# A change to a kernel

A Trainium2 kernel in Tile for eight cores. Each change is traced through the code before it is run; then its result is given, and at the end why.

## The inputs

From the reference program:

~~~python
D_MODEL = 2048
BATCH = 1
SEQ = 256
DEPTH = 2
HEAD_DIM = 128
N_Q_HEADS = 8
N_KV_HEADS = 2
GQA_GROUP = N_Q_HEADS // N_KV_HEADS
N_MEM_HEADS = 4
MEM_TOKENS = 256
SGU_GROUPS = 4
SGU_CHUNK = 128
Q_BLOCK = 128
GRID_W = 64
ROPE_THETA = 10000.0
N_BRANCH = 3
EPS = 1e-6
D_FF = -(-8 * D_MODEL // (3 * 256)) * 256
SGU_WIDTH = SGU_GROUPS * HEAD_DIM
Q_WIDTH = N_Q_HEADS * HEAD_DIM
KV_WIDTH = N_KV_HEADS * HEAD_DIM
MEM_WIDTH = N_MEM_HEADS * HEAD_DIM
GATE_WIDTH = N_BRANCH * D_MODEL
IN_WIDTH = 2 * SGU_WIDTH + Q_WIDTH + 2 * KV_WIDTH + MEM_WIDTH + GATE_WIDTH
SPLIT_IDX = [2 * SGU_WIDTH,
             2 * SGU_WIDTH + Q_WIDTH,
             2 * SGU_WIDTH + Q_WIDTH + KV_WIDTH,
             2 * SGU_WIDTH + Q_WIDTH + 2 * KV_WIDTH,
             2 * SGU_WIDTH + Q_WIDTH + 2 * KV_WIDTH + MEM_WIDTH]
kernel_name = "hybrid_gated_sgu_gqa_memxattn_encoder"
_drawn_inputs = setup_float32
def setup_float32(seed: int = 0) -> dict:
    key = jax.random.key(0)
    ks = jax.random.split(key, 24)
    f32 = jnp.float32
    def nrm(k, shape, fan_in):
        return jax.random.normal(k, shape, f32) * (fan_in ** -0.5)
    def gain(k, shape):
        return 1.0 + 0.05 * jax.random.normal(k, shape, f32)
    L = DEPTH
    return {
        "x": jax.random.normal(ks[0], (BATCH, SEQ, D_MODEL), f32),
        "mem": jax.random.normal(ks[1], (BATCH, MEM_TOKENS, D_MODEL), f32),
        "norm_mix": gain(ks[2], (L, D_MODEL)),
        "w_in": nrm(ks[3], (L, D_MODEL, IN_WIDTH), D_MODEL),
        "gate_b": 0.01 * jax.random.normal(ks[4], (L, N_BRANCH, D_MODEL), f32),
        "sgu_norm": gain(ks[5], (L, HEAD_DIM)),
        "sgu_w": nrm(ks[6], (L, SGU_GROUPS, SGU_CHUNK, SGU_CHUNK), SGU_CHUNK),
        "sgu_b": 1.0 + 0.05 * jax.random.normal(ks[7], (L, SGU_GROUPS, SGU_CHUNK), f32),
        "q_norm": gain(ks[8], (L, HEAD_DIM)),
        "k_norm": gain(ks[9], (L, HEAD_DIM)),
        "mem_norm": gain(ks[10], (L, D_MODEL)),
        "w_mem_kv": nrm(ks[11], (L, D_MODEL, 2 * MEM_WIDTH), D_MODEL),
        "mq_norm": gain(ks[12], (L, HEAD_DIM)),
        "mk_norm": gain(ks[13], (L, HEAD_DIM)),
        "w_br_sgu": nrm(ks[14], (L, SGU_WIDTH, D_MODEL), SGU_WIDTH),
        "w_br_attn": nrm(ks[15], (L, Q_WIDTH, D_MODEL), Q_WIDTH),
        "w_br_mem": nrm(ks[16], (L, MEM_WIDTH, D_MODEL), MEM_WIDTH),
        "w_out": nrm(ks[17], (L, D_MODEL, D_MODEL), D_MODEL),
        "norm_ffn": gain(ks[18], (L, D_MODEL)),
        "w_gate_up": nrm(ks[19], (L, D_MODEL, 2 * D_FF), D_MODEL),
        "w_down": nrm(ks[20], (L, D_FF, D_MODEL), D_FF),
    }
def setup_float32(seed=0):
    import zlib
    import numpy as np
    out = dict(_drawn_inputs(seed))
    spreads = {}
    factors = {'gate_b': 8.0,
     'q_norm': 8.0,
     'k_norm': 8.0,
     'mem_norm': 8.0,
     'mq_norm': 8.0,
     'mk_norm': 8.0}
    for name, (base, spread) in spreads.items():
        noise = np.random.default_rng([zlib.crc32(name.encode()), seed]).standard_normal(out[name].shape)
        drawn = base * np.exp(spread * noise) if base else spread * noise
        out[name] = __import__('jax').numpy.asarray(drawn.astype(out[name].dtype))
    for name, factor in factors.items():
        out[name] = (out[name] * factor).astype(out[name].dtype)
    return out
def setup_inputs():
    return {k: jnp.asarray(v).astype(jnp.bfloat16) for k, v in setup_float32(0).items()}
~~~

## The kernel

This version passes the check below.

~~~python
import numpy as np
import concourse.bass as bass
from concourse import mybir
BF = mybir.dt.bfloat16
F16 = mybir.dt.float16
F32 = mybir.dt.float32
ACT = mybir.ActivationFunctionType
ALU = mybir.AluOpType
AX = mybir.AxisListType
ET = mybir.EngineType
ALL = [list(range(8))]
EPS = 1e-6
D = 2048
FS = 704
def input_shard_spec():
    a = ("core_a", "core_b", "hbm")
    return {
        "gate_b": (None, None, a),
        "norm_ffn": (None, a),
        "w_out": (None, None, a),
        "w_down": (None, a, None),
        "w_br_sgu": (None, None, a),
        "w_br_attn": (None, None, a),
        "w_br_mem": (None, None, a),
    }
def rope_consts():
    half = 64
    inv = 10000.0 ** (-np.arange(0, half, 2, dtype=np.float32) / half)
    t = np.arange(256)
    ar = (t // 64).astype(np.float32)[:, None] * inv[None, :]
    ac = (t % 64).astype(np.float32)[:, None] * inv[None, :]
    c = np.concatenate([np.cos(ar), np.cos(ar), np.cos(ac), np.cos(ac)], 1)
    s = np.concatenate([-np.sin(ar), np.sin(ar), -np.sin(ac), np.sin(ac)], 1)
    o = np.stack([c, s], 0).reshape(2, 2, 128, 128).transpose(2, 0, 1, 3)
    return np.ascontiguousarray(o.astype(np.float32))
def kernel(tc, ins, outs):
    from contextlib import ExitStack
    with ExitStack() as es:
        _body(es, tc, ins, outs)
def _body(es, tc, ins, outs):
    nc = tc.nc
    out = outs[0]
    pid = nc.partition_id()
    V, S, P, T, SP = nc.vector, nc.scalar, nc.gpsimd, nc.tensor, nc.sync
    pool = es.enter_context(tc.sbuf_pool(name="sb", bufs=1))
    wp = es.enter_context(tc.sbuf_pool(name="w", bufs=1))
    tp = es.enter_context(tc.sbuf_pool(name="tmp", bufs=2))
    pp = es.enter_context(tc.psum_pool(name="ps", bufs=8))
    def ps(shape, dt=F32):
        return pp.tile(shape, dt, name="ps", tag="ps")
    def sb(shape, dt, name, bufs=None, tag=None):
        kw = {"name": name}
        if tag:
            kw["tag"] = tag
        if bufs:
            kw["bufs"] = bufs
        return tp.tile(shape, dt, **kw)
    xg = pool.tile([128, 2, 8, 256], F16, name="xg")
    x1g = pool.tile([128, 2, 8, 256], F16, name="x1g")
    yg = pool.tile([128, 2, 8, 256], F16, name="yg")
    bg = pool.tile([128, 2, 8, 256], F16, name="bg")
    rb = [pool.tile([128, 8, 256], BF, name=f"rb{b}") for b in range(2)]
    g1 = pool.tile([128, 8, 2, 130], F16, name="g1")
    gm0 = pool.tile([128, 8, 2, 64], F32, name="gm")
    gm = [gm0, gm0]
    sg1 = pool.tile([128, 8, 2], F32, name="sg1")
    sg2 = pool.tile([128, 8, 2], F32, name="sg2")
    res = pool.tile([128, 2, 256], F32, name="res")
    ygb = yg[:].bitcast(BF)
    ident = pool.tile([128, 128], BF, name="ident")
    identh = pool.tile([128, 128], F16, name="identh")
    identf = pool.tile([128, 128], F32, name="identf")
    onesf = pool.tile([128, 128], F32, name="onesf")
    onesb = pool.tile([128, 2], BF, name="onesb")
    vecs = pool.tile([52, 128], BF, name="vecs")
    vec0 = pool.tile([16, 128], BF, name="vec0")
    vt = pool.tile([128, 68], F32, name="vt")
    rope = sb([128, 2, 2, 128], F32, "rope", bufs=1, tag="ape")
    shared = [xg[:], x1g[:], yg[:], bg[:], rb[0][:], rb[1][:], g1[:], gm0[:],
              sg1[:], sg2[:]]
    cc = es.enter_context(tc.collective(replica_groups=ALL, shared_outs=shared, sems=32))
    sem_i = [0]
    tick = pool.tile([1, 1], F32, name="tick")
    def bcast(dst, src, pattern, kind="repeat"):
        s = cc.sems[sem_i[0]]
        sem_i[0] += 1
        inc = cc.remote_dma_broadcast_einops(dst, src, remote_sem=s, **{kind: pattern})
        cc.wait_inc(s, inc, acquire=[dst])
    es.enter_context(tc.manual_schedule(engines={ET.PE, ET.SP, ET.DVE, ET.Activation, ET.Pool}))
    wq = []
    hold = []
    def sync_dep(a, b, why):
        tc.add_manual_dep(a.ins, b.ins.name,
                          mybir.DependencyInfo(mybir.DependencyClass.Sync, mybir.DependencyReason.DATA), reason=why)
    def wdma(dst, src):
        d = SP.dma_start(out=dst, in_=src)
        if len(wq) >= 3:
            sync_dep(d, wq[-3], "dma window")
        while hold:
            sync_dep(d, hold.pop(), "exchange first")
        wq.append(d)
        return d
    W = {}
    def load_small(l):
        wi = ins["w_in"][l].rearrange("(r b p) n -> p b r n", b=2, p=128)
        W["s", l] = []
        for b in range(2):
            t = wp.tile([128, 8, 384], BF, name=f"ws{b}")
            for o, c0, n in ((128, 1024, 128), (0, 0, 64), (64, 512, 64), (256, 2048, 64), (320, 2560, 64)):
                wdma(t[:, :, o:o + n], wi[:, b, :, bass.ds(pid * n + c0, n)])
            W["s", l].append(t)
    def load_mem(l):
        wm = ins["w_mem_kv"][l].rearrange("(k p) n -> p k n", p=128)
        t = wp.tile([128, 16, 128], BF, name="wm")
        wdma(t[:, :, 0:64], wm[:, :, bass.ds(pid * 64, 64)])
        wdma(t[:, :, 64:128], wm[:, :, bass.ds(pid * 64 + 512, 64)])
        W["m", l] = t
    def load_gates(l, pieces=range(6)):
        wi = ins["w_in"][l].rearrange("(r b p) n -> p b r n", b=2, p=128)
        for i in pieces:
            b, br = i // 3, i % 3
            if True:
                t = wp.tile([128, 8, 256], BF, name="wg", tag="wbig", bufs=8)
                wdma(t[:], wi[:, b, :, bass.ds(pid * 256 + 3072 + br * 2048, 256)])
                W["g", l, b, br] = t
    def load_br(l):
        t = wp.tile([128, 8, 256], BF, name="wbsm")
        wdma(t[0:64], ins["w_br_sgu"][l].rearrange("(r p) n -> p r n", p=64))
        wdma(t[64:128], ins["w_br_mem"][l].rearrange("(r p) n -> p r n", p=64))
        W["bsm", l] = t
        t = wp.tile([128, 8, 256], BF, name="wba")
        wdma(t[:], ins["w_br_attn"][l].rearrange("(r p) n -> p r n", p=128))
        W["ba", l] = t
    def load_out(l):
        wo = ins["w_out"][l].rearrange("(r b p) n -> p b r n", b=2, p=128)
        for b in range(2):
            t = wp.tile([128, 8, 256], BF, name=f"wo{b}")
            wdma(t[:], wo[:, b])
            W["o", l, b] = t
    def load_gu(l, pieces):
        wu = ins["w_gate_up"][l].rearrange("(r b p) n -> p b r n", b=2, p=128)
        for i in pieces:
            b, h = i // 4, i % 4
            if True:
                t = wp.tile([128, 2, 2, FS], BF, name="wu", tag="wbig", bufs=8)
                for ab in range(2):
                    wdma(t[:, :, ab, :], wu[:, b, 2 * h:2 * h + 2, bass.ds(pid * FS + ab * 5632, FS)])
                W["u", l, b, h] = t
    def load_down(l):
        for j in range(6):
            n = 128 if j < 5 else 64
            t = wp.tile([n, 2048], BF, name=f"wd{j}")
            wdma(t[:], ins["w_down"][l][j * 128:j * 128 + n])
            W["d", l, j] = t
    xs = [x1g[:, c].rearrange("p r t -> p (r t)").bitcast(BF) for c in range(2)]
    ms = [rb[c][:].rearrange("p r t -> p (r t)") for c in range(2)]
    xown = sb([128, 2, 256], BF, "xown", bufs=1, tag="ysb")
    xr = ins["x"].rearrange("b (c p) d -> p (b c) d", p=128)
    mr = ins["mem"].rearrange("b (c p) d -> p (b c) d", p=128)
    SP.dma_start(out=vec0[:], in_=ins["norm_mix"][0].rearrange("(k p) -> k p", p=128))
    wdma(xs[0], xr[:, 0])
    wdma(xs[1], xr[:, 1])
    S.dma_start(out=vecs[0:32], in_=ins["mem_norm"].rearrange("l (k p) -> (l k) p", p=128))
    S.dma_start(out=vecs[32:34], in_=ins["norm_mix"][1][bass.ds(pid * 256, 256)].rearrange("(k p) -> k p", p=128))
    S.dma_start(out=vecs[34:38], in_=ins["norm_ffn"].rearrange("l (k p) -> (l k) p", p=128))
    S.dma_start(out=vecs[38:50], in_=ins["gate_b"].rearrange("l x (k p) -> (l x k) p", p=128))
    S.dma_start(out=vecs[50:52], in_=ins["sgu_b"][:, bass.ds(pid // 2, 1), :].rearrange("l o p -> (l o) p"))
    rc = nc.inline_tensor(rope_consts(), name="ropeconst")
    S.dma_start(out=rope[:], in_=rc[:, :, :, :])
    gq = sb([128, 4, 2, 128], BF, "gq", bufs=1, tag="mpe")
    gsg = pool.tile([128, 2, 64], BF, name="gsg")
    for i, nm in enumerate(("q_norm", "k_norm", "mq_norm", "mk_norm")):
        P.dma_start(out=gq[:, i], in_=ins[nm][:, :].partition_broadcast(128))
    P.dma_start(out=gsg[:],
                in_=ins["sgu_norm"][:, bass.ds((pid % 2) * 64, 64)].partition_broadcast(128))
    swr = sb([128, 2, 128], BF, "swr", bufs=1, tag="vsel")
    P.dma_start(out=swr[:], in_=ins["sgu_w"][:, bass.ds(pid // 2, 1), :, :].rearrange("l o p q -> p (l o) q"))
    load_small(0)
    SP.dma_start(out=xown[:], in_=ins["x"][:, :, bass.ds(pid * 256, 256)].rearrange("b (c p) d -> p (b c) d", p=128))
    wdma(ms[0], mr[:, 0])
    wdma(ms[1], mr[:, 1])
    mhalf = pool.tile([128, 2], F32, name="mhalf")
    V.memset(mhalf[:], -0.5)
    V.memset(onesf[:], 1.0)
    V.memset(onesb[:], 1.0)
    P.memset(identf[:], 0.0)
    P.affine_select(out=identf[:], in_=identf[:], compare_op=ALU.not_equal, fill=1.0, base=0,
                    pattern=[[-1, 128]], channel_multiplier=1)
    V.tensor_copy(ident[:], identf[:])
    V.tensor_copy(identh[:], identf[:])
    mh6 = pool.tile([128, 6], F32, name="mh6")
    V.memset(mh6[:], -0.5)
    def rstd_from(dst, ss, n, m=1.0):
        w = dst.shape[-1]
        P.tensor_scalar(dst, ss, m / n, EPS * m, ALU.mult, ALU.add)
        P.tensor_tensor(dst, dst, mh6[:, 0:w], ALU.pow)
    pv0 = ps([128, 1024], BF)
    T.transpose(pv0[:, 0:16], vec0[:], ident[0:16, 0:16])
    V.tensor_copy(vt[:, 0:16], pv0[:, 0:16])
    gl = sb([128, 1], F32, "gl", bufs=1)
    def act_table(fn):
        S.activation(gl[:], mhalf[:, 0:1], fn)
    act_table(ACT.Gelu)
    junk = yg[:, 0].rearrange("p r t -> p (r t)")
    ssq = pool.tile([128, 2], F32, name="ssq")
    rs = pool.tile([128, 2], F32, name="rs")
    for c in range(2):
        S.activation(junk, xs[c], ACT.Square, accum_out=ssq[:, c:c + 1])
    rstd_from(rs[:], ssq[:], D)
    for k4 in range(4):
        t = ps([128, 4, 256], BF)
        for j in range(4):
            for c in range(2):
                T.transpose(t[:, j, c * 128:(c + 1) * 128], xs[c][:, (k4 * 4 + j) * 128:(k4 * 4 + j + 1) * 128], ident[:])
        for j in range(4):
            k = k4 * 4 + j
            if j < 3:
                V.tensor_scalar(xg[:, k % 2, k // 2, :], t[:, j, :], vt[:, k:k + 1], None, ALU.mult)
            else:
                S.activation(xg[:, k % 2, k // 2, :], t[:, j, :], ACT.Copy, scale=vt[:, k:k + 1])
    tabs = [pool.tile([128, 4, 2, 128], F16, name=f"tab{l}") for l in range(2)]
    gmm = pool.tile([128, 2, 128], F32, name="gmm")
    gsf = pool.tile([128, 2, 64], F32, name="gsf")
    swT = pool.tile([128, 2, 128], BF, name="swT")
    def late_prep():
        pv = ps([128, 1024], BF)
        T.transpose(pv[:, 0:52], vecs[:], ident[0:52, 0:52])
        V.tensor_copy(vt[:, 16:68], pv[:, 0:52])
        t = ps([128, 4, 256], BF)
        for b in range(2):
            for c in range(2):
                T.transpose(t[:, b, c * 128:(c + 1) * 128], xown[:, c, b * 128:(b + 1) * 128], ident[:])
        V.tensor_copy(res[:], t[:, 0:2, :])
        t = ps([128, 1024], BF)
        for l in range(2):
            T.transpose(t[:, l * 128:(l + 1) * 128], swr[:, l, :], ident[:])
        V.tensor_copy(swT[:], t[:, 0:256].rearrange("p (l q) -> p l q", l=2))
        rope_tabs(P, 1)
        V.tensor_scalar(gsf[:], gsg[:], 128 ** 0.5, None, ALU.mult)
        P.tensor_tensor(gmm[:], gq[:, 2], gq[:, 3], ALU.mult)
    def rope_tabs(E, l):
        tab = tabs[l]
        for i in range(2):
            g = gq[:, i, l, :]
            gb = g.unsqueeze(1).broadcast_to([128, 2, 128])
            E.tensor_tensor(tab[:, 2 * i], rope[:, 0], gb, ALU.mult)
            gv = g.rearrange("p (h s d) -> p h s d", h=2, s=2)
            for c in range(2):
                tv = tab[:, 2 * i + 1, c, :].rearrange("p (h s d) -> p h s d", h=2, s=2)
                rv = rope[:, 1, c, :].rearrange("p (h s d) -> p h s d", h=2, s=2)
                for x in range(2):
                    E.tensor_tensor(tv[:, :, x, :], rv[:, :, x, :], gv[:, :, 1 - x, :], ALU.mult)
    memT = pool.tile([128, 16, 256], BF, name="memT")
    mssq = pool.tile([128, 2], F32, name="mssq")
    rsm = pool.tile([128, 2], F32, name="rsm")
    def mem_prep():
        for k4 in range(4):
            t = ps([128, 4, 256], BF)
            for j in range(4):
                for c in range(2):
                    T.transpose(t[:, j, c * 128:(c + 1) * 128], ms[c][:, (k4 * 4 + j) * 128:(k4 * 4 + j + 1) * 128], ident[:])
            V.tensor_copy(memT[:, k4 * 4:k4 * 4 + 4, :], t[:])
    def mem_stats():
        for c in range(2):
            S.activation(junk, ms[c], ACT.Square, accum_out=mssq[:, c:c + 1])
    def mem_rstd():
        rstd_from(rsm[:], mssq[:], D)
    MK = {}
    def mem_scale(E, l, hs=(0, 1)):
        wm = W["m", l]
        for h in hs:
            k = slice(h * 8, h * 8 + 8)
            E.tensor_tensor(wm[:, k, :].bitcast(F16), wm[:, k, :],
                            vt[:, 16 + 16 * l + 8 * h:24 + 16 * l + 8 * h].unsqueeze(2).broadcast_to([128, 8, 128]), ALU.mult)
    def mem_kv(l):
        wms = W["m", l][:].bitcast(F16)
        t = ps([128, 2, 128])
        for k in range(16):
            for c in range(2):
                T.matmul(t[:, c, :], memT[:, k, c * 128:(c + 1) * 128], wms[:, k, :], start=(k == 0 and c == 0),
                         stop=(k == 15 and c == 1))
        return t
    def mem_evac(l, t):
        mks = pool.tile([128, 2, 64], F32, name="mks")
        mvo = pool.tile([128, 2, 64], F16, name=f"mvo{l}")
        for c in range(2):
            V.tensor_scalar(mks[:, c, :], t[:, c, 0:64], rsm[:, c:c + 1], None, ALU.mult)
        bcast(gm[l][:], mks[:], "R p c d -> S p R c d")
        for c in range(2):
            V.tensor_scalar(mvo[:, c, :], t[:, c, 64:128], rsm[:, c:c + 1], None, ALU.mult)
        MK[l] = mvo
    def mk_prep1(l):
        mksel = sb([128, 2, 128], F32, "mksel", bufs=1)
        V.tensor_copy(mksel[:].rearrange("p c (r d) -> p r c d", r=2), gm[l][:, bass.ds((pid // 2) * 2, 2), :, :])
        st = sb([128, 2], F32, "mkst")
        jk = sb([128, 128], BF, "jk")
        for c in range(2):
            S.activation(jk[:], mksel[:, c, :], ACT.Square, accum_out=st[:, c:c + 1])
        rstd_from(st[:], st[:], 128)
        return mksel, st
    def mk_prep2(l, mksel, st):
        mkn = sb([128, 2, 128], F32, "mkn", bufs=1)
        t = ps([128, 512], F32)
        for c in range(2):
            V.scalar_tensor_tensor(mkn[:, c, :], mksel[:, c, :], st[:, c:c + 1], gmm[:, l, :], ALU.mult, ALU.mult)
            T.transpose(t[:, c * 128:(c + 1) * 128], mkn[:, c, :], identf[:])
        mkT = sb([128, 2, 256], F16, "mkT", bufs=1)
        V.tensor_copy(mkT[:, 0, :], t[:, 0:256])
        V.tensor_tensor(mkT[:, 1, :], t[:, 0:256], mkT[:, 0, :], ALU.subtract)
        return mkT
    def make_rsbc(rs_):
        t = ps([128, 2, 128])
        for c in range(2):
            dg = sb([128, 128], F32, "dg", bufs=2)
            V.tensor_scalar(dg[:], identf[:], rs_[:, c:c + 1], None, ALU.mult)
            T.matmul(t[:, c, :], onesf[:], dg[:], start=True, stop=True)
        o = sb([128, 256], F32, "rsbc")
        S.activation(o[:], t[:].rearrange("p c t -> p (c t)"), ACT.Copy)
        return o
    def softmax_exp(scores, scale, pref):
        mx = sb([128, 2], F32, pref + "mx")
        V.reduce_max(mx[:], scores[:], axis=AX.X)
        nb = sb([128, 2], F32, pref + "nb")
        V.scalar_tensor_tensor(nb[:], mx[:], -1.0, scale, ALU.mult, ALU.mult)
        pe = sb([128, 2, 256], F16, pref + "pe", bufs=1)
        sm = sb([128, 2], F32, pref + "sm")
        for c in range(2):
            S.activation(pe[:, c, :], scores[:, c, :], ACT.Exp, bias=nb[:, c:c + 1], scale=scale[:, c:c + 1],
                         accum_out=sm[:, c:c + 1])
        return pe, sm
    def softmax_T(pe, sm, pref):
        rc_ = sb([128, 2], F32, pref + "rc")
        V.reciprocal(rc_[:], sm[:])
        dg = sb([128, 2, 128], F16, "dgs", bufs=2)
        for c in range(2):
            V.tensor_scalar(dg[:, c, :], identh[:], rc_[:, c:c + 1], None, ALU.mult)
        t = ps([128, 2, 256])
        for c in range(2):
            for kc in range(2):
                T.matmul(t[:, kc, c * 128:(c + 1) * 128], pe[:, c, kc * 128:(kc + 1) * 128], dg[:, c, :],
                         start=True, stop=True)
        pt = sb([128, 2, 256], F16, pref + "pt", bufs=1)
        S.activation(pt[:, 0, :], t[:, 0, :], ACT.Copy)
        V.tensor_copy(pt[:, 1, :], t[:, 1, :])
        return pt
    def layer(l, rs, chunk):
        tab = tabs[l]
        psg = {}
        gq_ = []
        def gate_mm(b):
            for br in range(3):
                for R in range(8):
                    for blk in range(2):
                        def f(b=b, br=br, R=R, blk=blk):
                            if br not in psg:
                                psg[br] = ps([128, 2, 256])
                            T.matmul(psg[br][:, blk, :], W["g", l, b, br][:, R, blk * 128:(blk + 1) * 128],
                                     xg[:, b, R, :], start=(b == 0 and R == 0 and blk == 0),
                                     stop=(b == 1 and R == 7 and blk == 1))
                        yield f
        def pump(n):
            for _ in range(n):
                if gq_:
                    gq_.pop(0)()
        psA = [ps([128, 384]) for _ in range(2)]
        def small(b, cols=((0, 384),), hook=None):
            for c0, c1 in cols:
                for c in range(2):
                    for R in range(8):
                        T.matmul(psA[c][:, c0:c1], xg[:, b, R, c * 128:(c + 1) * 128], W["s", l][b][:, R, c0:c1],
                                 start=(b == 0 and R == 0), stop=(b == 1 and R == 7 and c1 == 384))
                    if c == 0 and hook:
                        hook()
        r2 = lambda x: x[:].rearrange("p c (r d) -> p r c d", r=2)
        qv = lambda x: x.rearrange("p c (h s d) -> p (c h) s d", h=2, s=2)
        def rope_ops(dst, z, ti, pref):
            ra = sb([128, 2, 128], F16, "ra", bufs=2)
            rb_ = sb([128, 2, 128], F16, "rbt", bufs=2)
            V.tensor_tensor(ra[:], z[:], tab[:, ti], ALU.mult)
            for i in range(2):
                V.tensor_tensor(qv(rb_[:])[:, :, i, :], qv(z[:])[:, :, 1 - i, :], qv(tab[:, ti + 1])[:, :, i, :], ALU.mult)
            V.tensor_tensor(dst[:], ra[:], rb_[:], ALU.add)
        gq_.extend(gate_mm(0))
        gq_.extend(gate_mm(1))
        if l == 0:
            small(0)
            late_prep()
            small(1, ((0, 256), (256, 384)))
            rsb = rs
        else:
            small(0, hook=rs[0])
            rsb = rs[1]()
            pump(16)
            small(1)
            tmk = mem_kv(1)
        send = sb([128, 2, 130], F16, "send", bufs=1)
        uv = sb([128, 2, 128], F16, "uv", bufs=1)
        vss = sb([128, 2], F32, "vss", bufs=1)
        jk = sb([128, 128], BF, "jk")
        for c in range(2):
            S.activation(uv[:, c, :], psA[c][:, 0:128], ACT.Gelu, scale=rsb[:, c:c + 1])
            V.tensor_scalar(send[:, c, 0:128], psA[c][:, 256:384], rsb[:, c:c + 1], None, ALU.mult)
        for c in range(2):
            S.activation(jk[:, 0:64], uv[:, c, 64:128], ACT.Square, accum_out=vss[:, c:c + 1])
        V.tensor_copy(send[:, :, 128:129].bitcast(BF), vss[:].unsqueeze(2))
        V.tensor_tensor(send[:, :, 129:130].bitcast(BF), vss[:].unsqueeze(2), send[:, :, 128:129].bitcast(BF), ALU.subtract)
        bcast(g1[:], send[:], "R p c d -> S p R c d")
        chunk("g1")
        zq = sb([128, 2, 128], F16, "zq", bufs=1)
        qss = sb([128, 2], F32, "qss", bufs=1)
        for c in range(2):
            S.activation(zq[:, c, :], psA[c][:, 128:256], ACT.Copy, scale=rsb[:, c:c + 1])
        for c in range(2):
            S.activation(jk[:], psA[c][:, 128:256], ACT.Square, scale=rsb[:, c:c + 1], accum_out=qss[:, c:c + 1])
        qr = sb([128, 2, 128], F16, "qr", bufs=1)
        rope_ops(qr, zq, 0, "q")
        qs = sb([128, 2], F32, "qs", bufs=1)
        rstd_from(qs[:], qss[:], 128)
        if l == 0:
            mem_stats()
            mem_rstd()
        act_table(ACT.Exp)
        t = ps([128, 1024], F16)
        for c in range(2):
            T.transpose(t[:, c * 128:(c + 1) * 128], qr[:, c, :], identh[:])
        qT = sb([128, 256], F16, "qT", bufs=1)
        S.activation(qT[:], t[:, 0:256], ACT.Copy)
        rsbc = make_rsbc(rsb)
        if l == 0:
            mem_prep()
            mem_scale(V, 0, (0,))
            mem_scale(P, 0, (1,))
        else:
            mem_evac(1, tmk)
            pump(10)
        ksel = sb([128, 2, 128], F16, "ksel", bufs=1)
        vsel = sb([128, 2, 128], F16, "vsel", bufs=1)
        qsel = sb([128, 2, 128], F16, "qsel", bufs=1)
        ss6 = sb([128, 6], F32, "ss6", bufs=1)
        V.tensor_copy(r2(ksel), g1[:, bass.ds((pid // 4) * 2, 2), :, 0:64])
        V.tensor_copy(r2(qsel), g1[:, bass.ds((pid // 2) * 2, 2), :, 64:128])
        V.tensor_reduce(ss6[:, 4:6], g1[:, bass.ds((pid // 2) * 2, 2), :, 128:130].bitcast(BF).rearrange("p r c n -> p c r n"),
                        axis=AX.XY, op=ALU.add)
        for c in range(2):
            S.activation(jk[:], ksel[:, c, :], ACT.Square, accum_out=ss6[:, c:c + 1])
        rstd_from(ss6[:, 0:2], ss6[:, 0:2], 128, 128.0)
        for c in range(2):
            S.activation(jk[:], qsel[:, c, :], ACT.Square, accum_out=ss6[:, 2 + c:3 + c])
        rstd_from(ss6[:, 2:6], ss6[:, 2:6], 128, 128.0)
        P.tensor_copy(r2(vsel), g1[:, bass.ds((pid // 4) * 2 + 4, 2), :, 0:64])
        kst, mst, sst = ss6[:, 0:2], ss6[:, 2:4], ss6[:, 4:6]
        t = ps([128, 1024], F16)
        for c in range(2):
            T.transpose(t[:, c * 128:(c + 1) * 128], qsel[:, c, :], identh[:])
        mqT = sb([128, 256], F16, "mqT", bufs=1)
        S.activation(mqT[:], t[:, 0:256], ACT.Copy)
        kr = sb([128, 2, 128], F16, "kr", bufs=1)
        rope_ops(kr, ksel, 2, "k")
        if l == 1:
            pump(14)
        dk = sb([128, 2, 128], F16, "dgs", bufs=2)
        for c in range(2):
            V.tensor_scalar(dk[:, c, :], identh[:], kst[:, c:c + 1], None, ALU.mult)
        t = ps([128, 2, 128])
        for c in range(2):
            T.matmul(t[:, c, :], kr[:, c, :], dk[:, c, :], start=True, stop=True)
        kT = sb([128, 256], F16, "kT", bufs=1)
        V.tensor_copy(kT[:], t[:].rearrange("p c t -> p (c t)"))
        sc = ps([128, 2, 256])
        for c in range(2):
            T.matmul(sc[:, c, :], qT[:, c * 128:(c + 1) * 128], kT[:], start=True, stop=True)
        def mem_scores(mkT):
            smc = ps([128, 2, 256])
            for i in range(2):
                for c in range(2):
                    T.matmul(smc[:, c, :], mqT[:, c * 128:(c + 1) * 128], mkT[:, i, :], start=(c == 0 and i == 0),
                             stop=(c == 1 and i == 1))
            return softmax_exp(smc, mst, "m")
        if l == 0:
            tmk = mem_kv(0)
            pea, sma = softmax_exp(sc, qs[:], "a")
            mem_evac(0, tmk)
            pump(16)
        else:
            mkp = mk_prep1(l)
            pea, sma = softmax_exp(sc, qs[:], "a")
            pump(8)
            mkT = mk_prep2(l, *mkp)
            pump(6)
            pem, smm = mem_scores(mkT)
        vh = sb([128, 2, 64], F16, "vh", bufs=1)
        for c in range(2):
            V.scalar_tensor_tensor(vh[:, c, :], uv[:, c, 64:128], sst[:, c:c + 1], gsf[:, l, :], ALU.mult, ALU.mult)
        pump(8)
        pta = softmax_T(pea, sma, "a")
        ysb = sb([128, 2, 256], F16, "ysb", bufs=1)
        t2 = ps([128, 2, 64])
        for c in range(2):
            T.matmul(t2[:, c, :], swT[:, l, :], vh[:, c, :], start=True, stop=True)
        pump(2)
        t = ps([128, 256])
        for kc in range(2):
            T.matmul(t[:], vsel[:, kc, :], pta[:, kc, :], start=(kc == 0), stop=(kc == 1))
        S.activation(ysb[:, 0, :], t[:], ACT.Copy)
        bcast(bg[:, 0], ysb[:, 0, :], "R p t -> S p R t")
        if l == 0:
            pump(14)
            mkT = mk_prep2(l, *mk_prep1(l))
            pump(10)
            pem, smm = mem_scores(mkT)
            pump(20)
        ptm = softmax_T(pem, smm, "m")
        ysg = sb([128, 2, 64], F16, "ysg", bufs=1)
        for c in range(2):
            V.scalar_tensor_tensor(ysg[:, c, :], t2[:, c, :], vt[:, 66 + l:67 + l], uv[:, c, 0:64], ALU.add, ALU.mult)
        t = ps([128, 1024], F16)
        for c in range(2):
            T.transpose(t[0:64, c * 128:(c + 1) * 128], ysg[:, c, :], identh[:])
        V.tensor_copy(ysb[0:64, 1, :], t[0:64, 0:256])
        t = ps([128, 256])
        for kc in range(2):
            T.matmul(t[64:128, :], MK[l][:, kc, :], ptm[:, kc, :], start=(kc == 0), stop=(kc == 1))
        S.activation(ysb[64:128, 1, :], t[64:128, :], ACT.Copy)
        bcast(bg[:, 1], ysb[:, 1, :], "R p t -> S p R t")
        chunk("bg")
        pump(96)
        gt = {}
        hb = sb([128, 6], F32, "hb", bufs=1)
        V.tensor_single_scalar(hb[:], vt[:, 54 + 6 * l:60 + 6 * l], 0.5, ALU.mult)
        for br in (1, 0, 2):
            tt = sb([128, 2, 256], F16, "gtt", bufs=2)
            V.tensor_tensor(tt[:], psg[br][:], rsbc[:].unsqueeze(1).broadcast_to([128, 2, 256]), ALU.mult)
            g = sb([128, 2, 256], F16, f"gt{br}", bufs=1)
            for blk in range(2):
                S.activation(g[:, blk, :], tt[:, blk, :], ACT.Tanh, bias=hb[:, 2 * br + blk:2 * br + blk + 1], scale=0.5)
            gt[br] = g
        ysend = sb([128, 2, 256], F16, "ysend", bufs=1)
        for blk in range(2):
            pa = ps([128, 256])
            psg_ = ps([128, 256])
            pm_ = ps([128, 256])
            cs = slice(blk * 128, (blk + 1) * 128)
            for R in range(8):
                T.matmul(pa[:], W["ba", l][:, R, cs], bg[:, 0, R, :], start=(R == 0), stop=(R == 7))
            for R in range(8):
                T.matmul(psg_[:], W["bsm", l][0:64, R, cs], bg[0:64, 1, R, :], start=(R == 0), stop=(R == 7))
                T.matmul(pm_[:], W["bsm", l][64:128, R, cs], bg[64:128, 1, R, :], start=(R == 0), stop=(R == 7))
            ta = sb([128, 256], F16, "ta", bufs=6, tag="f1")
            tb = sb([128, 256], F16, "tb", bufs=6, tag="f1")
            td = sb([128, 256], F16, "td", bufs=6, tag="f1")
            V.scalar_tensor_tensor(ta[:], gt[1][:, blk, :], 1.0, pa[:], ALU.add, ALU.mult)
            V.scalar_tensor_tensor(tb[:], gt[0][:, blk, :], 1.0, psg_[:], ALU.add, ALU.mult)
            V.tensor_tensor(ta[:], ta[:], tb[:], ALU.add)
            V.scalar_tensor_tensor(td[:], gt[2][:, blk, :], 1.0, pm_[:], ALU.add, ALU.mult)
            V.tensor_tensor(ysend[:, blk, :], ta[:], td[:], ALU.add)
            bcast(yg[:, blk], ysend[:, blk, :], "R p t -> S p R t")
        chunk("yg")
        po = [ps([128, 256]) for _ in range(2)]
        x1s = sb([128, 2, 256], F16, "x1s", bufs=1, tag="xsd")
        sq = sb([128, 2, 256], BF, "sq", bufs=1, tag="sqd")
        for blk in range(2):
            for R in range(8):
                T.matmul(po[blk][:], W["o", l, 0][:, R, blk * 128:(blk + 1) * 128], yg[:, 0, R, :], start=(R == 0), stop=False)
        for blk in range(2):
            for R in range(8):
                T.matmul(po[blk][:], W["o", l, 1][:, R, blk * 128:(blk + 1) * 128], yg[:, 1, R, :], start=False, stop=(R == 7))
            V.scalar_tensor_tensor(res[:, blk, :], po[blk][:], 0.5, res[:, blk, :], ALU.mult, ALU.add)
            V.tensor_scalar(x1s[:, blk, :], res[:, blk, :], vt[:, 50 + 2 * l + blk:51 + 2 * l + blk], None, ALU.mult)
            bcast(x1g[:, blk], x1s[:, blk, :], "R p t -> S p R t")
            S.activation(sq[:, blk, :], res[:, blk, :], ACT.Square)
        chunk("x1")
        return sq
    def stat_bcast(sq, dst):
        t = ps([128, 2, 2])
        for c in range(2):
            for blk in range(2):
                T.matmul(t[:, c, 0:1], sq[:, blk, c * 128:(c + 1) * 128], onesb[:, 0:1], start=(blk == 0), stop=(blk == 1))
        st = sb([128, 2], F32, "stt")
        V.tensor_copy(st[:], t[:, :, 0])
        bcast(dst[:], st[:], "R p c -> S p R c")
    def stat_rs(src):
        r = sb([128, 2], F32, "rstot")
        V.tensor_reduce(r[:], src[:].rearrange("p r c -> p c r"), axis=AX.X, op=ALU.add)
        rstd_from(r[:], r[:], D)
        return r
    def ffn(l, sq, chunk):
        pairs = [ps([128, 2, 256]) for _ in range(5)]
        tail = ps([128, 256])
        def gu(j, b, R):
            w = W["u", l, b, R // 2][:, R % 2]
            kw = dict(start=(b == 0 and R == 0), stop=(b == 1 and R == 7))
            if j < 5:
                for ab in range(2):
                    T.matmul(pairs[j][:, ab, :], w[:, ab, j * 128:(j + 1) * 128], x1g[:, b, R, :],
                             start=(b == 0 and R == 0 and ab == 0), stop=(b == 1 and R == 7 and ab == 1))
            else:
                for ab in range(2):
                    T.matmul(tail[ab * 64:ab * 64 + 64, :], w[:, ab, 640:704], x1g[:, b, R, :], **kw)
        for h in range(4):
            for j in range(6):
                for R in range(2 * h, 2 * h + 2):
                    gu(j, 0, R)
            if h == 0:
                stat_bcast(sq, sg1)
                rs1 = stat_rs(sg1)
            if h == 2:
                rb1 = make_rsbc(rs1)
        hs = {}
        for j in (5, 0, 1, 2, 3, 4):
            for R in range(8):
                gu(j, 1, R)
            n = 128 if j < 5 else 64
            pa = pairs[j][:, 0, :] if j < 5 else tail[0:64, :]
            pb = pairs[j][:, 1, :] if j < 5 else tail[64:128, :]
            t1 = sb([128, 256], F16, "t1", bufs=6, tag="f1")
            th = sb([128, 256], F16, "th", bufs=6, tag="f1")
            t2 = sb([128, 256], F16, "t2", bufs=6, tag="f1")
            h = sb([128, 256], BF, f"h{j}", bufs=1)
            V.tensor_tensor(t1[0:n], pa, rb1[0:n], ALU.mult)
            S.activation(th[0:n], t1[0:n], ACT.Tanh, scale=0.5)
            V.scalar_tensor_tensor(t2[0:n], pb, 0.5, rb1[0:n] if j < 5 else rb1[64:128], ALU.mult, ALU.mult)
            V.scalar_tensor_tensor(t1[0:n], th[0:n], 1.0, t1[0:n], ALU.add, ALU.mult)
            (V if j >= 3 and j < 5 else P).tensor_tensor(h[0:n], t1[0:n], t2[0:n], ALU.mult)
            hs[j] = h
        x2s = sb([128, 2, 256], F16 if l == 0 else BF, "x2s", bufs=1, tag="xsd")
        sq2 = sb([128, 2, 256], BF, "sq2", bufs=1, tag="sqd")
        def down(b, Rps):
            ts = {Rp: ps([128, 2, 256]) for Rp in Rps}
            parts = [((5, 0, 1, 2, 3, 4),)] if len(Rps) == 1 else [((5, 0, 1, 2),), ((3, 4),)]
            for (js,) in parts:
                for Rp in Rps:
                    for i in range(2):
                        d0 = (4 * Rp + 2 * i + b) * 128
                        for j in js:
                            n = 128 if j < 5 else 64
                            T.matmul(ts[Rp][:, i, :], W["d", l, j][0:n, d0:d0 + 128], hs[j][0:n, :],
                                     start=(j == 5 and i == 0), stop=(j == 4 and i == 1))
                    if js[-1] == 4:
                        if Rp % 2:
                            V.tensor_copy(ygb[:, b, 2 * Rp:2 * Rp + 2, :], ts[Rp][:])
                        else:
                            S.activation(ygb[:, b, 2 * Rp:2 * Rp + 2, :], ts[Rp][:], ACT.Copy)
        def fold(b):
            if l == 0:
                t = ps([128, 256])
                for R in range(8):
                    T.matmul(t[:], ident[:], rb[b][:, R, :], start=(R == 0), stop=(R == 7))
                V.tensor_tensor(res[:, b, :], t[:], res[:, b, :], ALU.add)
                V.tensor_scalar(x2s[:, b, :], res[:, b, :], vt[:, 48 + b:49 + b], None, ALU.mult)
                bcast(xg[:, b], x2s[:, b, :], "R p t -> S p R t")
                S.activation(sq2[:, b, :], res[:, b, :], ACT.Square)
                return
            t = ps([128, 2, 128])
            for c in range(2):
                cs = slice(c * 128, (c + 1) * 128)
                T.matmul(t[:, c, :], res[:, b, cs], identf[:], start=(c == 0), stop=False)
            for c in range(2):
                cs = slice(c * 128, (c + 1) * 128)
                for R in range(8):
                    T.matmul(t[:, c, :], rb[b][:, R, cs], ident[:], start=False, stop=(R == 7 and c == 1))
            fin = x2s[:, b, :].rearrange("p (c d) -> p c d", c=2)
            V.tensor_copy(fin, t[:])
            fv = xg[:, b].bitcast(BF).rearrange("p r (c d) -> p r c d", c=2)
            bcast(fv, fin, "R p c d -> S p R c d")
            ov = out[0].rearrange("(c p) (r b d) -> b c p r d", p=128, b=2, d=128)
            for c in range(2):
                SP.dma_start(out=ov[b, c], in_=fv[:, :, c, :])
        if l == 0:
            act_table(ACT.Gelu)
        down(0, (0, 1))
        down(0, (2,))
        down(0, (3,))
        bcast(rb[0][:], ygb[:, 0], "R p S t -> S p R t", kind="rearrange")
        chunk("a0")
        for Rp in range(3):
            down(1, (Rp,))
        fold(0)
        chunk("f0")
        down(1, (3,))
        bcast(rb[1][:], ygb[:, 1], "R p S t -> S p R t", kind="rearrange")
        chunk("a1")
        fold(1)
        chunk("f1")
        return sq2
    rope_tabs(V, 0)
    def chunk0(w):
        hold.append(P.memset(tick[:], 0.0))
        if w == "g1":
            load_mem(0)
            load_gates(0)
            load_br(0)
        elif w == "bg":
            load_out(0)
            load_gu(0, [0])
        elif w == "yg":
            load_gu(0, [1])
        elif w == "x1":
            load_gu(0, range(2, 8))
            load_down(0)
            load_small(1)
            load_mem(1)
        elif w == "a0":
            mem_scale(P, 1)
            load_gates(1, [0, 1])
        elif w == "a1":
            load_gates(1, [2])
    def chunk1(w):
        hold.append(P.memset(tick[:], 0.0))
        if w == "g1":
            load_br(1)
            load_out(1)
            load_gu(1, [0, 1])
            load_down(1)
        elif w == "bg":
            load_gu(1, [2])
        elif w == "yg":
            load_gu(1, [3])
        elif w == "x1":
            load_gu(1, range(4, 8))
    sq = layer(0, rs, chunk0)
    sq2 = ffn(0, sq, chunk0)
    def stat_l1():
        stat_bcast(sq2, sg2)
        hold.append(P.memset(tick[:], 0.0))
        load_gates(1, [3, 4, 5])
    rs_l1 = (stat_l1, lambda: stat_rs(sg2))
    sq = layer(1, rs_l1, chunk1)
    ffn(1, sq, chunk1)
~~~

## The check

Each version is built for the chip and then run in the instruction-level simulator with its race detector on. The run must end, and the outputs must be finite and agree with the reference within bounds. A version can fail by a data race, a semaphore race, a deadlock, NaN or inf, wrong values, a read of memory that it has not written, or a refusal by the build. The simulator fills memory that was never written with NaN and refuses most reads of bytes that still belong to an earlier tile. Tile gives a tile its slot at its first write; tiles of one tag take their slots in the order in which the code first writes them, while other ready work may be reordered; a deadlock over slots is found when the kernel is built.

## Change 1, to the kernel above

~~~diff
--- before.py
+++ after.py
@@ -142,16 +142,23 @@
         for i in pieces:
             b, h = i // 4, i % 4
             if True:
-                t = wp.tile([128, 2, 2, FS], BF, name="wu", tag="wbig", bufs=8)
-                for ab in range(2):
-                    wdma(t[:, :, ab, :], wu[:, b, 2 * h:2 * h + 2, bass.ds(pid * FS + ab * 5632, FS)])
+                t = wp.tile([128, 2, 2 * FS], BF, name="wu", tag="wbig", bufs=8)
+                R2 = slice(2 * h, 2 * h + 2)
+                wdma(t[:, :, 0:FS], wu[:, b, R2, bass.ds(pid * FS, FS)])
+                wdma(t[:, :, FS + 64:2 * FS], wu[:, b, R2, bass.ds(pid * FS + 5632, FS - 64)])
+                SP.dma_start(out=t[:, :, FS:FS + 64], in_=wu[:, b, R2, bass.ds(pid * FS + 5632 + FS - 64, 64)])
                 W["u", l, b, h] = t
     def load_down(l):
-        for j in range(6):
-            n = 128 if j < 5 else 64
-            t = wp.tile([n, 2048], BF, name=f"wd{j}")
-            wdma(t[:], ins["w_down"][l][j * 128:j * 128 + n])
+        wd = ins["w_down"][l]
+        for j in range(5):
+            t = wp.tile([128, 2048], BF, name=f"wd{j}")
+            wdma(t[:], wd[j * 128:j * 128 + 128])
             W["d", l, j] = t
+        t = wp.tile([128, 4, 256], BF, name="wd5")
+        v = wd[640:704].rearrange("p (q i c) -> i p q c", i=2, c=256)
+        for i in range(2):
+            wdma(t[64 * i:64 * i + 64], v[i])
+        W["d", l, 5] = t
     xs = [x1g[:, c].rearrange("p r t -> p (r t)").bitcast(BF) for c in range(2)]
     ms = [rb[c][:].rearrange("p r t -> p (r t)") for c in range(2)]
     xown = sb([128, 2, 256], BF, "xown", bufs=1, tag="ysb")
@@ -266,6 +273,8 @@
     def mem_rstd():
         rstd_from(rsm[:], mssq[:], D)
     MK = {}
+    outw = []
+    MKT = {}
     def mem_scale(E, l, hs=(0, 1)):
         wm = W["m", l]
         for h in hs:
@@ -275,11 +284,10 @@
     def mem_kv(l):
         wms = W["m", l][:].bitcast(F16)
         t = ps([128, 2, 128])
-        for k in range(16):
-            for c in range(2):
-                T.matmul(t[:, c, :], memT[:, k, c * 128:(c + 1) * 128], wms[:, k, :], start=(k == 0 and c == 0),
-                         stop=(k == 15 and c == 1))
-        return t
+        def mm(k, c):
+            T.matmul(t[:, c, :], memT[:, k, c * 128:(c + 1) * 128], wms[:, k, :], start=(k == 0 and c == 0),
+                     stop=(k == 15 and c == 1))
+        return t, [lambda k=k, c=c: mm(k, c) for k in range(16) for c in range(2)]
     def mem_evac(l, t):
         mks = pool.tile([128, 2, 64], F32, name="mks")
         mvo = pool.tile([128, 2, 64], F16, name=f"mvo{l}")
@@ -343,7 +351,7 @@
         S.activation(pt[:, 0, :], t[:, 0, :], ACT.Copy)
         V.tensor_copy(pt[:, 1, :], t[:, 1, :])
         return pt
-    def layer(l, rs, chunk):
+    def layer(l, rs, chunk, filler):
         tab = tabs[l]
         psg = {}
         gq_ = []
@@ -392,7 +400,6 @@
             rsb = rs[1]()
             pump(16)
             small(1)
-            tmk = mem_kv(1)
         send = sb([128, 2, 130], F16, "send", bufs=1)
         uv = sb([128, 2, 128], F16, "uv", bufs=1)
         vss = sb([128, 2], F32, "vss", bufs=1)
@@ -430,9 +437,9 @@
             mem_prep()
             mem_scale(V, 0, (0,))
             mem_scale(P, 0, (1,))
+            tmk, mms = mem_kv(0)
         else:
-            mem_evac(1, tmk)
-            pump(10)
+            pump(16)
         ksel = sb([128, 2, 128], F16, "ksel", bufs=1)
         vsel = sb([128, 2, 128], F16, "vsel", bufs=1)
         qsel = sb([128, 2, 128], F16, "qsel", bufs=1)
@@ -458,6 +465,11 @@
         rope_ops(kr, ksel, 2, "k")
         if l == 1:
             pump(14)
+        else:
+            for f in mms:
+                f()
+            mem_evac(0, tmk)
+            chunk("mk")
         dk = sb([128, 2, 128], F16, "dgs", bufs=2)
         for c in range(2):
             V.tensor_scalar(dk[:, c, :], identh[:], kst[:, c:c + 1], None, ALU.mult)
@@ -477,17 +489,12 @@
                              stop=(c == 1 and i == 1))
             return softmax_exp(smc, mst, "m")
         if l == 0:
-            tmk = mem_kv(0)
             pea, sma = softmax_exp(sc, qs[:], "a")
-            mem_evac(0, tmk)
-            pump(16)
+            pump(20)
         else:
-            mkp = mk_prep1(l)
+            pem, smm = mem_scores(MKT[1])
             pea, sma = softmax_exp(sc, qs[:], "a")
-            pump(8)
-            mkT = mk_prep2(l, *mkp)
-            pump(6)
-            pem, smm = mem_scores(mkT)
+            pump(14)
         vh = sb([128, 2, 64], F16, "vh", bufs=1)
         for c in range(2):
             V.scalar_tensor_tensor(vh[:, c, :], uv[:, c, 64:128], sst[:, c:c + 1], gsf[:, l, :], ALU.mult, ALU.mult)
@@ -555,6 +562,7 @@
             V.tensor_tensor(ysend[:, blk, :], ta[:], td[:], ALU.add)
             bcast(yg[:, blk], ysend[:, blk, :], "R p t -> S p R t")
         chunk("yg")
+        filler(0)
         po = [ps([128, 256]) for _ in range(2)]
         x1s = sb([128, 2, 256], F16, "x1s", bufs=1, tag="xsd")
         sq = sb([128, 2, 256], BF, "sq", bufs=1, tag="sqd")
@@ -568,6 +576,7 @@
             V.tensor_scalar(x1s[:, blk, :], res[:, blk, :], vt[:, 50 + 2 * l + blk:51 + 2 * l + blk], None, ALU.mult)
             bcast(x1g[:, blk], x1s[:, blk, :], "R p t -> S p R t")
             S.activation(sq[:, blk, :], res[:, blk, :], ACT.Square)
+        filler(1)
         chunk("x1")
         return sq
     def stat_bcast(sq, dst):
@@ -583,19 +592,18 @@
         V.tensor_reduce(r[:], src[:].rearrange("p r c -> p c r"), axis=AX.X, op=ALU.add)
         rstd_from(r[:], r[:], D)
         return r
-    def ffn(l, sq, chunk):
+    def ffn(l, sq, chunk, mid):
         pairs = [ps([128, 2, 256]) for _ in range(5)]
         tail = ps([128, 256])
         def gu(j, b, R):
             w = W["u", l, b, R // 2][:, R % 2]
-            kw = dict(start=(b == 0 and R == 0), stop=(b == 1 and R == 7))
             if j < 5:
                 for ab in range(2):
-                    T.matmul(pairs[j][:, ab, :], w[:, ab, j * 128:(j + 1) * 128], x1g[:, b, R, :],
+                    c0 = ab * (FS + 64) + j * 128
+                    T.matmul(pairs[j][:, ab, :], w[:, c0:c0 + 128], x1g[:, b, R, :],
                              start=(b == 0 and R == 0 and ab == 0), stop=(b == 1 and R == 7 and ab == 1))
             else:
-                for ab in range(2):
-                    T.matmul(tail[ab * 64:ab * 64 + 64, :], w[:, ab, 640:704], x1g[:, b, R, :], **kw)
+                T.matmul(tail[:], w[:, 640:768], x1g[:, b, R, :], start=(b == 0 and R == 0), stop=(b == 1 and R == 7))
         for h in range(4):
             for j in range(6):
                 for R in range(2 * h, 2 * h + 2):
@@ -605,6 +613,7 @@
                 rs1 = stat_rs(sg1)
             if h == 2:
                 rb1 = make_rsbc(rs1)
+                mid()
         hs = {}
         for j in (5, 0, 1, 2, 3, 4):
             for R in range(8):
@@ -621,20 +630,25 @@
             V.scalar_tensor_tensor(t2[0:n], pb, 0.5, rb1[0:n] if j < 5 else rb1[64:128], ALU.mult, ALU.mult)
             V.scalar_tensor_tensor(t1[0:n], th[0:n], 1.0, t1[0:n], ALU.add, ALU.mult)
             (V if j >= 3 and j < 5 else P).tensor_tensor(h[0:n], t1[0:n], t2[0:n], ALU.mult)
+            if j == 5:
+                V.tensor_copy(h[64:128], h[0:64])
             hs[j] = h
         x2s = sb([128, 2, 256], F16 if l == 0 else BF, "x2s", bufs=1, tag="xsd")
         sq2 = sb([128, 2, 256], BF, "sq2", bufs=1, tag="sqd")
         def down(b, Rps):
             ts = {Rp: ps([128, 2, 256]) for Rp in Rps}
-            parts = [((5, 0, 1, 2, 3, 4),)] if len(Rps) == 1 else [((5, 0, 1, 2),), ((3, 4),)]
-            for (js,) in parts:
+            parts = [(0, 1, 2, 5, 3, 4)] if len(Rps) == 1 else [(0, 1, 2), (5, 3, 4)]
+            for js in parts:
                 for Rp in Rps:
-                    for i in range(2):
-                        d0 = (4 * Rp + 2 * i + b) * 128
-                        for j in js:
-                            n = 128 if j < 5 else 64
-                            T.matmul(ts[Rp][:, i, :], W["d", l, j][0:n, d0:d0 + 128], hs[j][0:n, :],
-                                     start=(j == 5 and i == 0), stop=(j == 4 and i == 1))
+                    for j in js:
+                        for i in range(2):
+                            d0 = (4 * Rp + 2 * i + b) * 128
+                            if j < 5:
+                                w, hh = W["d", l, j][:, d0:d0 + 128], hs[j][:]
+                            else:
+                                hf = slice(64 * i, 64 * i + 64)
+                                w, hh = W["d", l, 5][hf, Rp, b * 128:b * 128 + 128], hs[5][hf]
+                            T.matmul(ts[Rp][:, i, :], w, hh, start=(j == 0 and i == 0), stop=(j == 4 and i == 1))
                     if js[-1] == 4:
                         if Rp % 2:
                             V.tensor_copy(ygb[:, b, 2 * Rp:2 * Rp + 2, :], ts[Rp][:])
@@ -664,7 +678,9 @@
             bcast(fv, fin, "R p c d -> S p R c d")
             ov = out[0].rearrange("(c p) (r b d) -> b c p r d", p=128, b=2, d=128)
             for c in range(2):
-                SP.dma_start(out=ov[b, c], in_=fv[:, :, c, :])
+                o = SP.dma_start(out=ov[b, c], in_=fv[:, :, c, :])
+                if b == 0 and c == 1:
+                    outw.append(o)
         if l == 0:
             act_table(ACT.Gelu)
         down(0, (0, 1))
@@ -687,20 +703,21 @@
         hold.append(P.memset(tick[:], 0.0))
         if w == "g1":
             load_mem(0)
-            load_gates(0)
+            load_gates(0, [0, 1, 2])
+        elif w == "mk":
+            load_gates(0, [3, 4, 5])
             load_br(0)
         elif w == "bg":
             load_out(0)
-            load_gu(0, [0])
+            load_mem(1)
+            mem_scale(P, 1)
         elif w == "yg":
-            load_gu(0, [1])
+            load_gu(0, [0, 1])
         elif w == "x1":
             load_gu(0, range(2, 8))
             load_down(0)
             load_small(1)
-            load_mem(1)
         elif w == "a0":
-            mem_scale(P, 1)
             load_gates(1, [0, 1])
         elif w == "a1":
             load_gates(1, [2])
@@ -710,19 +727,33 @@
             load_br(1)
             load_out(1)
             load_gu(1, [0, 1])
-            load_down(1)
         elif w == "bg":
             load_gu(1, [2])
         elif w == "yg":
             load_gu(1, [3])
         elif w == "x1":
             load_gu(1, range(4, 8))
-    sq = layer(0, rs, chunk0)
-    sq2 = ffn(0, sq, chunk0)
+            load_down(1)
+    m1 = []
+    def fill0(i):
+        if i == 0:
+            m1.extend(mem_kv(1))
+            for f in m1[1][:12]:
+                f()
+        else:
+            for f in m1[1][12:]:
+                f()
+            mem_evac(1, m1[0])
+    def mid0():
+        MKT[1] = mk_prep2(1, *mk_prep1(1))
+    def none(*a):
+        pass
+    sq = layer(0, rs, chunk0, fill0)
+    sq2 = ffn(0, sq, chunk0, mid0)
     def stat_l1():
         stat_bcast(sq2, sg2)
         hold.append(P.memset(tick[:], 0.0))
         load_gates(1, [3, 4, 5])
     rs_l1 = (stat_l1, lambda: stat_rs(sg2))
-    sq = layer(1, rs_l1, chunk1)
-    ffn(1, sq, chunk1)
+    sq = layer(1, rs_l1, chunk1, none)
+    ffn(1, sq, chunk1, none)
~~~

### Trace

1. The hunks, in order.
 - `load_gu`: the `wbig` tile becomes [128,2,1408], filled by two windowed DMAs and one plain SP DMA.
 - `load_down`: `wd5` becomes [128,4,256], with two 64-partition halves.
 - `outw`, `MKT`: Python containers. `mem_kv`: returns a PSUM tile and 32 deferred matmuls.
 - `layer`: new `filler`. The layer 0 memory product moves ahead of `dk`, with a new chunk "mk". Layer 1 loses `mem_kv`, `mem_evac`, `mk_prep1` and `mk_prep2` and reads `MKT[1]`. Pump counts change.
 - `ffn`: new `mid`; the tail product is one matmul; `h5` is duplicated to partitions 64:128; `down` is reordered, with `wd5` halves for j=5.
 - Output DMA of b=0, c=1: recorded in `outw`.
 - Chunks: gates 3–5, `load_br(0)`, `load_mem(1)`, `mem_scale(P, 1)`, gate/up pieces and `load_down(1)` move. `fill0` and `mid0` are added.

2. Gate/up columns. The DMAs write 0:704 (a), 768:1408 (b 0..639) and 704:768 (b 640..703), so all 1408 columns are written. In `gu`, `c0 = ab * (FS + 64) + j * 128` gives 0 and 768 at j=0, 256 and 1024 at j=2, and 512 and 1280 at j=4, which ends at 1408. The tail reads 640:768, which is a's last 64 then b's first-omitted 64. Its output partitions 0:64 and 64:128 match `pa` and `pb`. The plain DMA lacks the window, but Tile tracks its write into the same tile. Closed.

3. `wbig` slots, 8 of them. Order: gates0 0–5, gu0 6–13, gates1 14–19, gu1 20–27. gu0 piece 2 (index 8) needs gate 0 of layer 0, finished by `pump(96)`. Gates1 piece 0 (14) needs gu0 piece 0, read in `gu(j, 0, R)` before "a0". gu1 piece 2 (22) needs gates1 piece 0, read by the first 16 pumped matmuls. Could SP block a load that PE needs first? Gates 3–5 of layer 1 are issued in `stat_l1`, ahead of it. Gates 3–5 of layer 0 now follow `mem_evac(0)`, which needs only earlier loads. Closed.

4. `wm` for layer 1. `load_mem(1)` in chunk "bg" refills the one slot; the last layer 0 readers are the `mms` matmuls, issued earlier. `mem_scale(P, 1)` follows its load and reads `vt` columns 32:48, written in `late_prep`. `fill0(0)` reads it after "yg". The producer comes first. Closed.

5. Deferred product PSUM. `tmk` of layer 1 takes its slot at `m1[1][:12]`, before `po`. It is written through k=15, c=1, then read by `mem_evac`. Its bank is its own, so `start` at k=0, c=0 clears only that bank. In `ffn(0)` five pairs plus the tail hold 6 banks, leaving 2 for the statistic, `rsbc` and the key transpose, each drained by already placed V or S work. No slot cycle appears.

6. Remote reuse of `gm0`. Could a core's layer 1 keys overwrite a peer's `gm0` before the peer has copied layer 0 keys? V writes `mks` after `V.scalar_tensor_tensor(res[:, blk, :], po[blk][:], ...)`, which needs `yg` from every core. A peer's `yg` follows its reading of all `bg[:, 1]`, and its own `bg[:, 1]` send follows `ptm`, hence `mk_prep1(0)`. The receive chain closes it. Broadcast calls number 13 per layer plus one for `sg2`, 27 in all, below `sems=32`.

7. `mkT` has one buffer. Layer 0 reads end in `mem_scores`, before `mid0` writes again; layer 1 then only reads `MKT[1]`. `mst` is set before `mem_scores(MKT[1])`. Closed.

8. `wd5` values. `"p (q i c) -> i p q c"` maps column q·512 + i·256 + c. `down` wants d0 = Rp·512 + i·256 + b·128, so `[hf, Rp, b * 128:b * 128 + 128]` is right; for Rp=3, i=1, b=1 both give 1920. `V.tensor_copy(h[64:128], h[0:64])` follows Pool's write of `h[0:n]`, a tracked dependency, and is a single-input copy. The tile shrinks from 4096 to 2048 bytes per partition. Values are right.

9. Accumulation in `down`. The first matmul is j=0, i=0 with `start`, clearing the bank's bits; j=0, i=1 finds its columns clear and overwrites. The last is j=4, i=1. With two Rps, the parts (0,1,2) and (5,3,4) keep each bank's order. Flags are sound.

10. Row tiles in `down`. For j=5 the inner loop now issues, back to back:
 - i=0: `W["d", l, 5][0:64, ...]`, `hs[5][0:64]`, into `ts[Rp][:, 0, :]`;
 - i=1: `W["d", l, 5][64:128, ...]`, `hs[5][64:128]`, into `ts[Rp][:, 1, :]`.
 The operands start at partitions 0 and 64, so the two run on different row tiles of the array. `ts[Rp]` is [128,2,256] fp32: 2048 bytes, exactly one bank. Both write all four quadrants of it, in columns 0:256 and 256:512.

11. Does something order the pair? Both are TensorE instructions, so Tile leaves them in queue order and no wait stands between them. Queue order is not enough here: the Trainium skill's TensorE page says that matmuls on differing row groups overlap, with starts about 4 ns apart. Disjoint columns do not help. The PSUM page of the Trainium skill says that different row tiles may not access one bank at the same time, and that two such writes in one bank × quadrant raised the collision error from 4 fp32 columns up; here there are 256.

12. Do the neighbours separate them? Before the pair stands j=2, i=1 (or j=2 of the part before) on all 128 rows, and after it j=3, i=0 on all rows. Neither lies between the two halves. The branch stage, by contrast, interleaves rows 0:64 and 64:128 into separate tiles `psg_` and `pm_`. Previously j=5 used only rows 0:64 for both i. The pair therefore recurs for each Rp and b, first in `down(0, (0, 1))` of layer 0.

13. Weighing: layout, slots, remote ordering and flags close. The row-tile pair of step 10 is in every schedule, is unordered, and hits one bank. A PSUM bank conflict is the forecast, first in layer 0's down projection. What remains uncertain is whether the simulator models this TensorE-to-TensorE overlap.

Verdict before the run: it fails with a data race (chance of passing: 17 in 100).

### Result

The version failed with a data race.

~~~text
concourse.bass_interp.WorkerRaceCondition: Worker process crashed during simulation: 1 (exit code 1), 2 (exit code 1), 3 (exit code 1), 4 (exit code 1), 5 (exit code 1), 6 (exit code 1), 7 (exit code 1), 8 (exit code 1)
Worker 1 raised bass_rust.PsumBankConflict: PSUM bank conflict (core 0): PE WRITE(ps_1250) and the earlier PE WRITE(ps_1250) both use PSUM bank 0, partitions 0-31, and nothing orders them: the earlier instruction is PE instruction #1170 and engine PE is only synchronized with PE instructions through #1080. PSUM collision: two Tensor Engine matmuls from different row tiles (stationary operands at SBUF partitions 0 and 64, tiling mode 64x128) write the same PSUM bank quadrant (partitions 0-127 and 0-127) without ordering. The PE array runs different row tiles of one tiling mode concurrently; on  [cut]
Prior Instruction I-1264 :  PE Matmult out=[dt.float32@ps_1250_set:[[512, 128], [1, 256]]] in=[dt.bfloat16@h5_1115_set:[[256, 64], [1, 256]], dt.bfloat16@wd5_956_set:[[1024, 64], [1, 128]]] start_tensor_calc=False stop_tensor_calc=False tile_size=(64, 128) tile_position=(0, 0) ldweights=False  layer=timed_kernel
Current Instruction I-1265 :  PE Matmult out=[dt.float32@ps_1250_set+256:[[512, 128], [1, 256]]] in=[dt.bfloat16@h5_1115_set+16384:[[256, 64], [1, 256]], dt.bfloat16@wd5_956_set+65536:[[1024, 64], [1, 128]]] start_tensor_calc=False stop_tensor_calc=False tile_size=(64, 128) tile_position=(64, 0) ldweights=False  layer=timed_kernel
Prior Instruction Traceback:
File "kernel.py", line 39, in kernel
_body(es, tc, ins, outs)
File "kernel.py", line 752, in _body
sq2 = ffn(0, sq, chunk0, mid0)
File "kernel.py", line 686, in ffn
down(0, (0, 1))
File "kernel.py", line 651, in down
T.
~~~

## Trying a fix

Steps 10 and 11 found it: PE instructions I-1264 and I-1265 read `wd5` and `h5` from partitions 0 and 64 and write both halves of `ps_1250`, bank 0. A repair must take both products off separate row tiles; zero-padding `h5` keeps the `wd5` layout and bank count.

~~~diff
--- before.py
+++ after.py
@@ -632,5 +632,9 @@
             (V if j >= 3 and j < 5 else P).tensor_tensor(h[0:n], t1[0:n], t2[0:n], ALU.mult)
             if j == 5:
-                V.tensor_copy(h[64:128], h[0:64])
+                hd = sb([128, 2, 256], BF, "hd", bufs=1)
+                V.memset(hd[:], 0.0)
+                V.tensor_copy(hd[0:64, 0, :], h[0:64])
+                V.tensor_copy(hd[64:128, 1, :], h[0:64])
+                h = hd
             hs[j] = h
         x2s = sb([128, 2, 256], F16 if l == 0 else BF, "x2s", bufs=1, tag="xsd")
@@ -647,6 +651,5 @@
                                 w, hh = W["d", l, j][:, d0:d0 + 128], hs[j][:]
                             else:
-                                hf = slice(64 * i, 64 * i + 64)
-                                w, hh = W["d", l, 5][hf, Rp, b * 128:b * 128 + 128], hs[5][hf]
+                                w, hh = W["d", l, 5][:, Rp, b * 128:b * 128 + 128], hs[5][:, i, :]
                             T.matmul(ts[Rp][:, i, :], w, hh, start=(j == 0 and i == 0), stop=(j == 4 and i == 1))
                     if js[-1] == 4:
~~~

Every matmul of `down` now contracts all 128 partitions, so no row tiles remain there. The zeros cancel the other half of `wd5`, whose bytes are all loaded. `hd` adds 1024 bytes per partition against the 2048 that `wd5` gave up, and no PSUM slot. The run stopped in layer 0's `down`, so a fault in layer 1 or in the moved key exchange could still show. Chance of passing: 84 in 100.

The patched version passed the check.

The run confirms that `down` passes with each j=5 product on all 128 partitions, and that no second fault showed; the patched version was not run on a chip. The patch cures the fault: row tiles 0 and 64 are gone from `down`. It gives up the overlap of the two 64-row products, half of each now multiplying zeros. The try's "A repair must take both products off separate row tiles" is too strict: the row tiles could also stay, with a PSUM tile of its own for each `i`.

## Why change 1 failed

The deciding rule is on the PSUM page of the Trainium skill: different row tiles may not write one bank × quadrant at the same time, disjoint columns included. The page measured error 1004 from 4 columns upward, so a chip would be harmed. The passing kernel was protected by `hs[j][0:n, :]` with n=64 for both `i`, a single row tile.

The trace in hindsight. The forecast was right, and steps 10 and 11 decided it.

Step 12 is false in "Before the pair stands j=2, i=1 (or j=2 of the part before)". In `down(0, (0, 1))` that holds for Rp=0 only; before the Rp=1 pair stands j=4, i=1 of Rp=0. The conclusion that nothing lies between the two halves holds.

The result settles step 13's doubt: the detector does model this TensorE-to-TensorE overlap.

To carry over. When matmuls with no wait or explicit drain between them use different row tiles of one tiling mode, such as operands at partitions 0:64 and 64:128, check that they write different PSUM banks or different quadrants of one bank, since queue order and disjoint columns do not separate them.
